# A change to a kernel

A Trainium2 kernel in raw Bass. Each change is traced through the code before it is run; then its result is given, and at the end why.

## The inputs

From the reference program:

~~~python
D_MODEL = 1024
BATCH = 1
SEQ = 1024
DEPTH = 1
HEAD_DIM = 64
N_HEADS_DIL = 8
N_HEADS_NA = 8
D_DIL = N_HEADS_DIL * HEAD_DIM
D_NA = N_HEADS_NA * HEAD_DIM
D_MIX = D_DIL + D_NA
DIL_PATTERNS = ((128, 1), (512, 4), (2048, 16))
DIL_BLOCK = 64
GRID_W = 64
NA_KH = 8
NA_KW = 16
NA_QCB = NA_KW
NA_KCB = 2 * NA_KW
D_FF = 2816
N_MOD = 9
DEEPNORM_ALPHA = (2.0 * DEPTH) ** 0.25
DEEPNORM_BETA = (8.0 * DEPTH) ** -0.25
LN_EPS = 1e-5
NEG_INF = -1e30
kernel_name = "hybrid_dilated_neighbourhood_macaron_encoder"
_drawn_inputs = setup_inputs
def setup_inputs(seed: int = 0) -> dict:
    key = jax.random.key(seed)
    ks = jax.random.split(key, 20)
    f32 = jnp.float32
    L, D = DEPTH, D_MODEL
    def nrm(k, shape, scale):
        return jax.random.normal(k, shape, f32) * scale
    x = nrm(ks[0], (BATCH, SEQ, D), 1.0)
    c = nrm(ks[1], (BATCH, D), 1.0)
    w_ada = nrm(ks[2], (L, D, N_MOD * D), D ** -0.5)
    b_ada = nrm(ks[3], (L, N_MOD * D), 0.02)
    ffn1_w_gate = nrm(ks[4], (L, D, D_FF), D ** -0.5 * DEEPNORM_BETA)
    ffn1_w_up = nrm(ks[5], (L, D, D_FF), D ** -0.5 * DEEPNORM_BETA)
    ffn1_w_down = nrm(ks[6], (L, D_FF, D), D_FF ** -0.5 * DEEPNORM_BETA)
    qk_a = nrm(ks[7], (L, D, 2 * D_DIL), D ** -0.5)
    v_a = nrm(ks[8], (L, D, D_DIL), D ** -0.5 * DEEPNORM_BETA)
    qk_b = nrm(ks[9], (L, D, 2 * D_NA), D ** -0.5)
    v_b = nrm(ks[10], (L, D, D_NA), D ** -0.5 * DEEPNORM_BETA)
    w_in = jnp.concatenate([qk_a, v_a, qk_b, v_b], axis=-1)
    rpb = nrm(ks[11], (L, N_HEADS_NA, 2 * NA_KH - 1, 2 * NA_KW - 1), 0.1)
    w_out = nrm(ks[12], (L, D_MIX, D), D_MIX ** -0.5 * DEEPNORM_BETA)
    ffn2_w_gate = nrm(ks[13], (L, D, D_FF), D ** -0.5 * DEEPNORM_BETA)
    ffn2_w_up = nrm(ks[14], (L, D, D_FF), D ** -0.5 * DEEPNORM_BETA)
    ffn2_w_down = nrm(ks[15], (L, D_FF, D), D_FF ** -0.5 * DEEPNORM_BETA)
    ln_g = 1.0 + nrm(ks[16], (L, 3, D), 0.02)
    ln_b = nrm(ks[17], (L, 3, D), 0.02)
    return {"x": x, "c": c, "w_ada": w_ada, "b_ada": b_ada,
            "ffn1_w_gate": ffn1_w_gate, "ffn1_w_up": ffn1_w_up, "ffn1_w_down": ffn1_w_down,
            "w_in": w_in, "rpb": rpb, "w_out": w_out,
            "ffn2_w_gate": ffn2_w_gate, "ffn2_w_up": ffn2_w_up, "ffn2_w_down": ffn2_w_down,
            "ln_g": ln_g, "ln_b": ln_b}
def setup_inputs(seed=0):
    import zlib
    import numpy as np
    out = dict(_drawn_inputs(seed))
    spreads = {}
    factors = {'b_ada': 8.0, 'rpb': 8.0}
    for name, (base, spread) in spreads.items():
        noise = np.random.default_rng([zlib.crc32(name.encode()), seed]).standard_normal(out[name].shape)
        drawn = base * np.exp(spread * noise) if base else spread * noise
        out[name] = __import__('jax').numpy.asarray(drawn.astype(out[name].dtype))
    for name, factor in factors.items():
        out[name] = (out[name] * factor).astype(out[name].dtype)
    return out
~~~

## The kernel

This version passes the check below. Parts that the changes do not touch are left out, as marked.

~~~python
import math
from contextlib import ExitStack
import concourse.bass as bass
import concourse.mybir as mybir
import numpy as np
F32 = mybir.dt.float32
F32R = mybir.dt.float32r
ALU = mybir.AluOpType
ACT = mybir.ActivationFunctionType
AX = mybir.AxisListType
P = 128
S = 1024
D = 1024
F = 2816
N_MOD = 9
KT = D // P
TT = S // P
NB = 512
HALVES = S // NB
FC = F // P
PAIRS = FC // 2
EARLY = 6
M_LATER = (2 * PAIRS + EARLY) * 256
M_FIRST = N_MOD * D - M_LATER
ALPHA = 2.0 ** 0.25
EPS = 1e-5
HD = 64
# ... lines 28 to 30 left out
CL = 4
CQ = P // CL
CK = S // CL
BAND = 256
BAND_W = 384
CLS_W = CK + CK - CQ
A_W = BAND_W + CLS_W
# ... lines 38 to 42 left out
QR, QC = 8, 16
KH, KW = 8, 16
KR, KC = 12, 32
B_K = KR * KC
CBS = COLS // QC
RBS = ROWS // QR
RC = 4
TAB_R, TAB_W = 23, 64
# ... lines 51 to 66 left out
        at = (h % 2) * A_W
# ... lines 68 to 87 left out
    def ps(self, name, shape, dt=F32):
        return self.stack.enter_context(self.nc.psum_tensor(name, shape, dt))
    def sem(self, name):
        return self.nc.alloc_semaphore(name=name)
def modulation_phase(nc, top, c, w_ada, b_ada, ident_in, rpb, mods, ident, cs, tab, mod_col, x, acc, nrm):
    n = 4
    cw = M_FIRST // n
    tw = cw // 4
    rows = M_FIRST // P
    in_ld, w_ld = top.sem("m_in_ld"), [top.sem(f"m_w_ld{b}") for b in range(n)]
    x_ld = [top.sem(f"m_x_ld{t}") for t in range(TT)]
    b_ld, grid_ld, summed = top.sem("m_b_ld"), top.sem("m_grid_ld"), top.sem("m_summed")
# ... lines 100 to 104 left out
    with ExitStack() as st:
# ... lines 106 to 173 left out
        def _(dve):
# ... lines 175 to 180 left out
            def normalise(g):
                for t in (2 * g, 2 * g + 1):
                    dve.wait_ge(x_ld[t], 16)
                    ln.statistics(dve, acc[:, t, :], t)
                ln.coefficients(dve, g)
            for i in range(n):
                dve.wait_ge(mm_done, i + 1)
                for j in range(4):
                    at = cw * i + tw * j
# ... lines 190 to 202 left out
class Normaliser:
    def __init__(self, nc, top, a, tag, groups=((0, 1), (2, 3), (4, 5), (6, 7))):
        self.nc, self.groups = nc, groups
        self.sm = a.sb(tag + "_sm", [P, TT, 20])
        self.eps = a.sb(tag + "_eps", [P, 1])
        self.small, self.eps_set = top.sem(tag + "_small"), top.sem(tag + "_eps_set")
        self.var_done, self.std_done, self.coef_done = (top.sem(f"{tag}_{n}") for n in ("var", "std", "coef"))
        self.normed = top.sem(tag + "_normed")
        self.count = 0
    def chained(self, dve, ins):
        self.count += 1
        ins.then_inc(self.small, 1)
        dve.wait_ge(self.small, self.count)
    def statistics(self, dve, of, t):
        nc, s_ = self.nc, self.sm[:, t, :]
        if t == 0:
# ... lines 219 to 225 stand in the diff
        if g == 0:
            act.wait_ge(self.eps_set, 1)
        for t in self.groups[g]:
            nc.scalar.activation(self.sm[:, t, 14:15], self.sm[:, t, 13:14], ACT.Sqrt,
                                 bias=self.eps[:, 0:1]).then_inc(self.std_done, 1)
    def coefficients(self, dve, g):
        nc = self.nc
        first, last = self.groups[g][0], self.groups[g][-1]
        mean, var, std, y_, a_, b_, r, nb = (self.sm[:, first:last + 1, i] for i in range(12, 20))
        dve.wait_ge(self.std_done, last + 1)
        self.chained(dve, nc.vector.reciprocal(y_, std))
        self.chained(dve, nc.vector.scalar_tensor_tensor(a_, var, EPS, y_, ALU.add, ALU.mult))
        self.chained(dve, nc.vector.scalar_tensor_tensor(b_, a_, -0.5, y_, ALU.mult, ALU.mult))
        self.chained(dve, nc.vector.scalar_tensor_tensor(r, b_, 1.5, y_, ALU.add, ALU.mult))
        nc.vector.scalar_tensor_tensor(nb, mean, -1.0, r, ALU.mult, ALU.mult).then_inc(self.coef_done, 1)
    def normalise(self, act, to, of, t):
        act.wait_ge(self.coef_done, [t in g for g in self.groups].index(True) + 1)
        self.nc.scalar.activation(to, of, ACT.Identity, bias=self.sm[:, t, 19:20],
                                  scale=self.sm[:, t, 18:19]).then_inc(self.normed, 1)
class Leaving:
    ON_POOL = 2
    def __init__(self, nc, top, a, tag, acc, rows, lng, lnb, out=None):
        self.nc, self.acc, self.rows, self.lng, self.lnb, self.out = nc, acc, rows, lng, lnb, out
        self.ln = Normaliser(nc, top, a, tag + "_leave")
        self.bc_ld, self.gained, self.stored = (top.sem(f"{tag}_leave_{n}") for n in ("bc_ld", "gained", "stored"))
# ... lines 251 to 266 left out
        nc, acc, rows = self.nc, self.acc, self.rows
# ... lines 268 to 274 left out
    def normalise(self, act):
        for g in range(TT // 2):
            self.ln.root(act, g)
            for t in (2 * g, 2 * g + 1):
                self.ln.normalise(act, self.acc[:, t, :], self.acc[:, t, :], t)
    def summed(self, dve, t):
        self.ln.statistics(dve, self.acc[:, t, :], t)
        if t % 2 == 0 and t > 0:
            self.ln.coefficients(dve, t // 2 - 1)
# ... lines 284 to 290 left out
    def shift(self, dve, t):
        nc, acc = self.nc, self.acc
        if t < TT - 1:
            dve.wait_ge(self.gained, t + 1)
        else:
            dve.wait_ge(self.ln.normed, TT)
            nc.vector.tensor_tensor(acc[:, t, :], acc[:, t, :], self.rows[:, 0, :], ALU.mult).then_inc(self.gained_v, 1)
            dve.wait_ge(self.gained_v, 1)
        nc.vector.tensor_tensor(acc[:, t, :], acc[:, t, :], self.rows[:, 1, :], ALU.add).then_inc(self.shifted_v, 1)
def boundary_phase(nc, top, tag, acc, mod_col, ident, ut_hi, ut_lo, enter, nrm=None, store=None, prefetch=None,
                   loaded=(), split_first=None, begin=None, mods=None):
    def sem(name):
        return top.sem(f"{tag}_{name}")
# ... lines 304 to 307 left out
    w_hi, w_lo = sem("w_hi"), sem("w_lo")
# ... lines 309 to 311 left out
    MB = 4
# ... lines 313 to 439 left out
class Region:
    def __init__(self, nc, base):
        self.nc, self.base, self.end = nc, base, base
# ... lines 443 to 446 left out
    def at(self, name, shape, offset, dt=F32):
        return self.nc.alloc_sbuf_tensor_at(name, shape, dt, offset=self.base + offset)
NU_F = 2 * PAIRS
HK = KT // 2
SLOT = HK * NB
B11, B21, T1, T2, B22, T3, T4 = range(7)
MOVING = {1: B11, 2: B21, 5: T1, 6: T2, 3: B22, 7: T3, 4: T4}
RING = 8
# ... lines 455 to 461 stand in the diff
        seq += [(j, 2), (j, 5), (j, 6), (j, 3), (j, 7)]
        if j + 1 < NU_F:
            seq.append((j + 1, 1))
        seq.append((j, 4))
    return seq
class FfnMemory:
# ... lines 468 to 474 stand in the diff
        at_aw = m.end - base
        if ada:
            self.aw = m.sb(tag + "_aw", [P, HK, 256])
# ... lines 478 to 506 stand in the diff
        return top.sem(f"{tag}_{name}")
    seq = product_order()
    at = {x: PLAIN + n for n, x in enumerate(seq)}
    N = PLAIN + len(seq)
    W_ALL = N - SPARE
    S_ALL = 4 * (NU_F - 2)
    gate_v, up_v = (w.rearrange("(k p) n -> p k n", p=P) for w in weights[:2])
    down_v = weights[2].rearrange("(f p) n -> p f n", p=P)
# ... lines 515 to 522 left out
    def prod(x):
        return blk(4 + x)
# ... lines 525 to 534 left out
    raw_ld, p_st = [sem(f"raw_ld{i}") for i in range(2)], [sem(f"p_st{i}") for i in range(4)]
# ... lines 536 to 538 left out
    t_done, t_hi, t_lo = sem("t_done"), sem("t_hi"), sem("t_lo")
# ... lines 540 to 549 stand in the diff
    if ada is not None:
        cs, w_ada, b_ada, mods = ada
        arow = mem.arow
        aws = (mem.aw[:, :, :], flat[:, 8:10, :].rearrange("p b n -> p (b n)").rearrange("p (k n) -> p k n", k=HK))
        a_ld, b_ld, a_st = ([sem(f"{x}{i}") for i in range(2)] for x in ("a_ld", "b_ld", "a_st"))
        a_mm, a_part, a_row = sem("a_mm"), sem("a_part"), sem("a_row")
    with ExitStack() as st:
        ps = Parts(nc, st).ps(tag + "_ps", [P, 8, NB])
        ln = None if ready else Normaliser(nc, top, mem.small, tag + "_in")
        lv = Normaliser(nc, top, mem.small, tag + "_lv", ((0, 1), (2, 3), (4, 5), (6,), (7,)))
        block = st.enter_context(nc.Block())
        XB, YB, ZB = (0, 3), (1, 4), (2, 5)
        TURN = (6, 7, 2, 5)
# ... lines 563 to 580 left out
        def op_at(j, i):
# ... lines 582 to 589 stand in the diff
            return step_of(2 * c + 1) + 2
        @block.sync
        def _(sp):
            def load(j):
                q = j // 2
                if 2 <= j < 4:
                    sp.wait_ge(w_lo, 2 * j + 2)
                elif j >= 4:
                    sp.wait_ge(w_lo, op_at(j - 2, 4) + 1)
                    sp.wait_ge(s_done, 4 * (j - 3))
# ... lines 600 to 635 stand in the diff
                for t in range(TT):
                    sp.dma_start(keep[P * t:P * t + P, :], acc[:, t, :]).then_inc(kept, 16)
# ... lines 638 to 669 stand in the diff
                        sp.wait_ge(shifted_p, t + 1)
# ... lines 671 to 681 left out
        def _(pool):
            pool.wait_ge(mod_done[1], HK)
            for k in range(HK):
# ... lines 685 to 691 left out
                nc.gpsimd.tensor_tensor(t_sum(T3, k), b22(k), b12(k), ALU.subtract).then_inc(t_done, 1)
                pool.wait_ge(lo_b, k + 1)
                pool.wait_ge(t_done, summed_at(T1, k))
                nc.gpsimd.tensor_tensor(b22(k), b22(k), t_sum(T1, k), ALU.subtract).then_inc(t_done, 1)
            pool.wait_ge(t_done, summed_at(T2, HK - 1))
            for k in range(HK):
# ... lines 698 to 703 stand in the diff
                a11, a12, a21, a22 = r[:, 0:HK, 0:P], r[:, HK:KT, 0:P], r[:, 0:HK, P:2 * P], r[:, HK:KT, P:2 * P]
                for x, (i, of, with_, how) in enumerate(((5, a21, a22, ALU.add), (6, sums[:, 0], a11, ALU.subtract),
                                                         (3, a12, sums[:, 1], ALU.subtract),
                                                         (7, a11, a21, ALU.subtract))):
                    if j >= 3:
                        pool.wait_ge(w_lo, op_at(j - 1, i) + 1)
# ... lines 710 to 723 stand in the diff
                act.wait_ge(tr_done, y + 1)
                k = (y if y < KT else half1(y))
                m = 16 * j_mod + k
                shift, scale = mod_col[:, m:m + 1], mod_col[:, m + 8:m + 9]
                to = b1m[:, k // HK, k % HK, :] if y < KT else b22(k % HK)
                nc.scalar.activation(to, ps[:, TURN[y % 4], :], ACT.Identity, bias=shift,
# ... lines 730 to 818 left out
            for k in range(HK):
                modulate(KT + 2 * k + 1)
                act.wait_ge(mod_done[0], HK + k + 1)
                nc.scalar.copy(uh[:, T4, k, :], b12(k)).then_inc(hi_a, 1)
                act.wait_ge(mod_done[1], HK + k + 1)
                nc.scalar.copy(uh[:, B22, k, :], b22(k)).then_inc(hi_b, 1)
# ... lines 825 to 828 left out
            plain_out(4)
# ... lines 830 to 844 stand in the diff
                if RING + 4 <= n < PLAIN:
                    if n == RING + 4:
                        act.wait_ge(mm, RING + HK)
# ... lines 848 to 854 left out
                if ada is not None:
                    if n == PLAIN + 1:
                        load_ada(1)
                    for h in range(2, 2 * ROUNDS):
                        if n == step_of(h - 2) + 2:
                            act.wait_ge(a_mm, h - 1)
                            load_ada(h)
                    for c in range(ROUNDS):
                        if n == row_step(c) + 2:
# ... lines 864 to 883 stand in the diff
            lv.root(act, 3)
            lv.root(act, 4)
        @block.vector
        def _(dve):
            def modulate(y):
# ... lines 889 to 891 left out
                shift, scale = mod_col[:, m:m + 1], mod_col[:, m + 8:m + 9]
                to = b1m[:, k // HK, k % HK, :] if y < KT else b12(k)
# ... lines 894 to 916 left out
            def out_of_banks(j, i):
                s = j % 2
                if i == 2:
                    combine(j, 0, c11, YB[s], t1_out, t_(j, 0), at[j, 2])
                if i == 3:
                    combine(j, 1, c12, ZB[s], t2_out, t_(j, 2), at[j, 3])
                if i == 7:
                    combine(j, 2, c22, XB[s], t5_out, t_(j, 1), at[j, 7])
                if i == 4 and j % 2:
# ... lines 926 to 939 stand in the diff
                    dve.wait_ge(done, u + 1)
                    dve.wait_ge(silu_d, 3 * (q - 1) + x + 1)
                    nc.vector.tensor_tensor(to, to, sil(x), ALU.mult).then_inc(pr, 1)
            if ln is not None:
                for t in range(TT // 2):
                    ln.statistics(dve, acc[:, t, :], t)
# ... lines 946 to 980 left out
            def modulation(c):
                dve.wait_ge(a_mm, 2 * c + 2)
                dve.wait_ge(b_ld[c % 2], 16 * (c // 2 + 1))
                if c >= 2:
                    dve.wait_ge(a_st[c % 2], 16 * (c // 2))
                row = arow[0:1, c % 2, :]
                nc.vector.tensor_tensor(row, ps[0:1, 6 + c % 2, 0:AW], arow[32:33, c % 2, :],
                                        ALU.add).then_inc(a_part, 1)
                for j in range(1, 4):
# ... lines 990 to 1002 stand in the diff
                    lo(n + LEAD - SPARE)
                if n == RING + 4:
                    dve.wait_ge(mm, RING + HK)
# ... lines 1006 to 1012 left out
                    out_of_banks(*seq[n - 1 - PLAIN])
# ... lines 1014 to 1062 stand in the diff
                for i in range(2):
                    cols = slice(NB * i, NB * i + NB)
                    nc.vector.scalar_tensor_tensor(acc[:, t, cols], acc[:, t, cols], mean, mem.rows[:, 0, cols],
                                                   ALU.subtract, ALU.mult).then_inc(gained_v, 1)
                for i in range(2):
                    cols = slice(NB * i, NB * i + NB)
                    dve.wait_ge(gained_v, 2 * (t - 6) + i + 1)
                    nc.vector.scalar_tensor_tensor(acc[:, t, cols], acc[:, t, cols], r, mem.rows[:, 1, cols],
                                                   ALU.mult, ALU.add).then_inc(shifted_v, 1)
        @block.tensor
        def _(pe):
            def turn(y):
# ... lines 1075 to 1079 left out
                for g in range(TT // 2):
                    done = nc.tensor.transpose(ps[:, TURN[y % 4], P * g:P * g + P],
                                               nrm[y // KT][:, g, P * k:P * k + P], ident[:, :])
                done.then_inc(tr_done, 1)
            def multiply(bank, o, high, low, fresh, closed):
                wh, wl = op(o)
                for k in range(HK):
                    for m, (l, r) in enumerate(((wh, high), (wh, low), (wl, high))):
                        done = nc.tensor.matmul(ps[:, bank, :], l[:, k, :], r[:, k, :],
# ... lines 1089 to 1133 left out
            def modulate(h):
# ... lines 1135 to 1140 left out
                for j in range(4):
                    k = HK * (h % 2) + j
                    done = nc.tensor.matmul(ps[32 * j:32 * j + 1, 6 + c % 2, 0:AW], cs[:, k:k + 1], aws[h % 2][:, j, :],
# ... lines 1144 to 1158 left out
            def bank_free(b):
                if b < 3:
                    pe.wait_ge((c21_s, c11, c12)[b], (PAIRS - 1, NU_F - 3, NU_F - 3)[b])
                elif b < 6:
                    pe.wait_ge((pr, c11, c12)[b - 3], (4 * PAIRS, NU_F - 2, NU_F - 2)[b - 3])
                else:
# ... lines 1165 to 1192 stand in the diff
    return ([(P * n, 1) for n in NAT] + [(o, 1) for o in OFFS]
            + [(CL * P * c + r, CL) for r in range(CL) for c in range(2)])
# ... lines 1195 to 1219 left out
def attention_phase(nc, top, tag, w_in, w_at, w_next, y_at, ut_hi, ut_lo, scratch, ident, bias_in, tab, y_t,
                    weights, pj, begun, ahead=None):
    dil = tag == "a"
    NC = 4 if dil else 3
    W = NC * P
    HT = TT // HALVES
    NV = A_VT if dil else (ROWS // RC) * CBS
    VB = 4
# ... lines 1228 to 1233 left out
    def sem(name):
        return top.sem(f"{tag}_{name}")
    w_ld, b_ld, w_hi, w_lo = sem("w_ld"), sem("b_ld"), sem("w_hi"), sem("w_lo")
# ... lines 1237 to 1248 left out
        sm = a.sb(tag + "_sm", [P, 2, 4])
# ... lines 1250 to 1593 left out
def output_projection_phase(nc, top, w_out, y_t, h_t, ut_hi, ut_lo, acc, w, gates, lng, lnb):
    y_ld = [top.sem(f"o_y_ld{b}") for b in range(2)]
    w_ld = [top.sem(f"o_w_ld{b}") for b in range(2)]
    h_ld, scaled = top.sem("o_h_ld"), top.sem("o_scaled")
    y_hi, y_lo, w_hi, w_lo = top.sem("o_y_hi"), top.sem("o_y_lo"), top.sem("o_w_hi"), top.sem("o_w_lo")
    mm, out = top.sem("o_mm"), top.sem("o_out")
    NT = TT * HALVES
    BANKS = 8
# ... lines 1602 to 1606 left out
        ps = a.ps("o_ps", [P, BANKS, NB])
# ... lines 1608 to 1676 left out
def kernel_program(nc, x, c, w_ada, b_ada, g1, u1, d1, w_in, rpb, w_out, g2, u2, d2, ln_g, ln_b,
# ... lines 1678 to 1684 left out
    with ExitStack() as st:
        top = Parts(nc, st)
# ... lines 1687 to 1689 left out
        acc = top.sb("acc", [P, TT, D])
        base = -(-nc.sbuf_base // 32) * 32
        def gate(j):
            return mods[:, (3 * j + 2) * D:(3 * j + 3) * D]
        def first_values(k, wh, wl, pj, ut_hi, ut_lo):
            for n, (l, r) in enumerate(((wh, ut_hi), (wh, ut_lo), (wl, ut_hi))):
# ... lines 1696 to 1702 stand in the diff
                    start(mem.nrm)
            with nc.cleanup_on_exit():
                ffn_phase(nc, top, tag, mem, weights, j, gate(j), 0.5, acc, mod_col, ident, hid, h_in, ada,
                          ln_g[0, j:j + 1, :], ln_b[0, j:j + 1, :], out, start is not None, keep)
# ... lines 1707 to 1750 left out
    arrays.update(identity=np.eye(P, dtype=np.float32), dilated_bias=dilated_bias(),
                  window_masks=window_masks())
# ... lines 1753 to 1762 left out
~~~

## The check

Each version is built for the chip and then run in the instruction-level simulator with its race detector on. The run must end, and the outputs must be finite and agree with the reference within bounds. A version can fail by a data race, a semaphore race, a deadlock, NaN or inf, wrong values, a read of memory that it has not written, or a refusal by the build. The simulator fills memory that was never written with NaN and refuses most reads of bytes that still belong to an earlier tile.

## Change 1, to the kernel above

~~~diff
--- before.py
+++ after.py
@@ -219,7 +219,11 @@
             nc.vector.memset(self.eps[:, :], EPS).then_inc(self.eps_set, 1)
         nc.vector.bn_stats(s_[:, 0:6], of[:, 0:NB])
         self.chained(dve, nc.vector.bn_stats(s_[:, 6:12], of[:, NB:D]))
-        nc.vector.bn_aggr(s_[:, 12:14], s_[:, 0:12]).then_inc(self.var_done, 1)
+        self.both(t)
+    def half(self, dve, of, t, i):
+        self.chained(dve, self.nc.vector.bn_stats(self.sm[:, t, 6 * i:6 * i + 6], of[:, NB * i:NB * i + NB]))
+    def both(self, t):
+        self.nc.vector.bn_aggr(self.sm[:, t, 12:14], self.sm[:, t, 0:12]).then_inc(self.var_done, 1)
     def root(self, act, g):
         nc = self.nc
         act.wait_ge(self.var_done, self.groups[g][-1] + 1)
@@ -455,7 +459,17 @@
 LEAD = 5
 PLAIN = 16
 SPARE = PLAIN - RING
-LAST = 3
+BL = 4 * NB
+KD = PAIRS
+ND = 7 * KD
+DSLOT = 6
+DRING = 4
+LAST = 4
+A11, A12, A22, S1, S2, S3, S4 = range(7)
+DOWN_A = (A11, A12, S2, S1, S4, S3, A22)
+X_BANKS, Y_BANKS = (0, 1, 2, 6), (3, 4, 5, 7)
+IN_X = (True, False, True, False, False, True, True)
+OPENS, CLOSES = (0, 1, 3), (1, 4, 6)
 def product_order():
     seq = [(2, 1)]
     for j in range(2, NU_F):
@@ -468,7 +482,6 @@
     def __init__(self, nc, tag, base, ada):
         m = Region(nc, base)
         self.raw = m.sb(tag + "_raw", [P, 2, KT, 2 * P])
-        at_a = m.end - base
         self.ops = [m.sb(tag + "_ops0", [P, 2, 4, HK, P], F32R), None]
         at_s = m.end - base
         self.sums = m.sb(tag + "_sums", [P, 4, HK, P])
@@ -478,29 +491,27 @@
             self.arow = m.sb(tag + "_arow", [33, 2, 256])
         else:
             m.sb(tag + "_space", [P, D])
-        self.small = m
-        at_small, m.end = m.end, m.end + (672 if ada else 1344)
         at_l = m.end - base
         self.ul = m.sb(tag + "_ul", [P, 7, HK, NB], F32R)
         at_h = m.end - base
         self.uh = m.sb(tag + "_uh", [P, 7, HK, NB], F32R)
         self.ops[1] = m.sb(tag + "_ops1", [P, 2, 4, HK, P], F32R)
-        self.top = m.end
-        m.end = at_small
+        self.small = m
         self.nrm = [m.at(tag + "_nrm0", [P, TT // 2, D], at_h + 4 * SLOT * 5),
                     m.at(tag + "_nrm1", [P, TT // 2, D], at_h + 4 * SLOT * 2)]
         self.b1m = m.at(tag + "_b1m", [P, 2, HK, NB], at_l + 4 * SLOT * 5)
-        self.wd = m.at(tag + "_wd", [P, 2, 2, D], 0)
-        self.hd = m.at(tag + "_hd", [P, 2, 2, NB], at_s)
+        n_l, n_h = at_l // BL, at_h // BL
+        self.blocks = m.at(tag + "_blocks", [P, n_h + 36, NB], 0)
+        self.t2 = [n_l + 8 + k for k in range(KD)]
+        self.t1 = [n_l + 19 + k if k < 9 else n_h + k - 1 for k in range(KD)]
+        self.t3 = [8 + k if k < 8 else n_h + 2 + k for k in range(KD)]
+        self.slots = [2 * s if s < 4 else at_s // BL + 2 * (s - 4) for s in range(DSLOT)]
+        self.dh = m.at(tag + "_dh", [P, DRING, 2, NB], at_h, F32R)
+        self.dl = m.at(tag + "_dl", [P, DRING, 2, NB], at_l, F32R)
+        self.tb = m.at(tag + "_tb", [P, 8, NB], at_h + 16 * BL)
         self.gates = m.at(tag + "_gates", [P, D], at_aw)
-        self.rows = m.at(tag + "_rows", [P, 2, D], at_h + 4 * SLOT * 6)
-        self.ev = m.at(tag + "_ev", [P, 4, NB], at_h + 4 * SLOT * 5)
-        whole = (0, 2, 3)
-        part = (2 * SLOT // 2, 3 * SLOT // 2, 4 * SLOT)
-        self.wdh = [m.at(f"{tag}_wdh{i}", [P, 2, D], at_h + 4 * SLOT * whole[i], F32R) for i in range(3)]
-        self.wdl = [m.at(f"{tag}_wdl{i}", [P, 2, D], at_l + 4 * SLOT * whole[i], F32R) for i in range(3)]
-        self.hdh = [m.at(f"{tag}_hdh{i}", [P, 2, NB], at_h + 4 * part[i], F32R) for i in range(3)]
-        self.hdl = [m.at(f"{tag}_hdl{i}", [P, 2, NB], at_l + 4 * part[i], F32R) for i in range(3)]
+        self.ev = m.at(tag + "_ev", [P, 4, NB], at_h + 24 * BL)
+        self.rows = m.at(tag + "_rows", [P, 2, D], at_h + 28 * BL)
 def ffn_phase(nc, top, tag, mem, weights, j_mod, gate, resid, acc, mod_col, ident, hid, h_in, ada, lng, lnb, out,
               ready, keep):
     def sem(name):
@@ -540,10 +551,12 @@
     s_done, w_hi, w_lo, mm = sem("s_done"), sem("w_hi"), sem("w_lo"), sem("mm")
     t1_out, t5_out, t2_out, silu_d, silu_p = sem("t1"), sem("t5"), sem("t2"), sem("silu"), sem("silu_p")
     c11, c12, c22, c21_s, pr = sem("c11"), sem("c12"), sem("c22"), sem("c21_s"), sem("pr")
-    wd_ld, hd_ld = [sem(f"wd_ld{i}") for i in range(2)], [sem(f"hd_ld{i}") for i in range(2)]
+    sum_st, mixed = [sem(f"sum_st{i}") for i in range(4)], sem("mixed")
     g_ld, g_half, h_ld = sem("g_ld"), sem("g_half"), [sem(f"h_ld{t}") for t in range(TT)]
-    wd_hi, wd_lo, hd_hi, hd_lo = sem("wd_hi"), sem("wd_lo"), sem("hd_hi"), sem("hd_lo")
-    d_mm, d_gated, d_out, bc_ld, gained = sem("d_mm"), sem("d_gated"), sem("d_out"), sem("bc_ld"), sem("gained")
+    d_ld, tw_ld = [sem(f"d_ld{i}") for i in range(DSLOT)], [sem(f"tw_ld{i}") for i in range(4)]
+    tw, t4_done, d_hi, d_lo = sem("tw"), sem("t4"), sem("d_hi"), sem("d_lo")
+    t_out, c_out, d_mm, d_gated = sem("t_out"), sem("c_out"), sem("d_mm"), sem("d_gated")
+    d_out, bc_ld, gained = sem("d_out"), sem("bc_ld"), sem("gained")
     shifted_p, shifted_v, gained_v, stored = sem("shifted_p"), sem("shifted_v"), sem("gained_v"), sem("stored")
     AW = 256
     ROUNDS = (N_MOD * D - M_FIRST) // AW
@@ -582,8 +595,31 @@
             return at[j, i] - SPARE
         def half1(y):
             return (y - KT) // 2 + HK * (y % 2)
-        def group(n):
-            return n // PAIRS, n % PAIRS
+        def stage(n):
+            return n // KD, n % KD
+        def steps_done(n):
+            r, k = stage(n)
+            return r * (KD + 3) + k + (4 if k == KD - 1 else 1)
+        def tile_done(r, t):
+            last = KD - 1 if r < 6 else KD - LAST
+            return r * (KD + 3) + last + t + 1
+        def loads_of(n):
+            return 2 if stage(n)[0] in (0, 1, 4, 6) else 1
+        def landed(n):
+            return 16 * sum(loads_of(m) for m in range(n % DSLOT, n + 1, DSLOT))
+        def weight_block(n):
+            r, k = stage(n)
+            return (mem.t2[k], mem.slots[n % DSLOT] + 1, mem.t2[k], mem.t1[k], mem.slots[n % DSLOT] + 1, mem.t3[k],
+                    mem.slots[n % DSLOT] + 1)[r]
+        def one(b):
+            return mem.blocks[:, b, :]
+        def operands(n):
+            a, b = sorted((mem.slots[n % DSLOT], weight_block(n)))
+            return mem.blocks[:, a:b + 1:b - a, :]
+        def held(n):
+            return 0 if mem.slots[n % DSLOT] < weight_block(n) else 1
+        def bank(r, t):
+            return (X_BANKS if IN_X[r] else Y_BANKS)[t]
         def step_of(h):
             return PLAIN + 1 + 12 * h // 5
         def row_step(c):
@@ -600,36 +636,38 @@
                 view = gate_v if j % 2 == 0 else up_v
                 sp.dma_start(raw[:, j % 2], view[:, :, 2 * P * q:2 * P * q + 2 * P]).then_inc(raw_ld[j % 2], 16)
             def store_hidden(q):
-                order = (0, 3, 1, 2) if q == 0 else range(4)
-                for n, x in enumerate(order):
-                    c, half = ((0, 0), (0, 1), (1, 1), (1, 0))[x]
+                for n, x in enumerate((0, 3, 1, 2) if q == 0 else range(4)):
+                    if x == 1:
+                        continue
                     sp.wait_ge(pr, 4 * q + n + 1)
-                    sp.dma_start(hid[2 * q + c, :, NB * half:NB * half + NB], prod(x)).then_inc(p_st[x], 16)
-            def load_down(n):
-                if n == 0:
-                    sp.wait_ge(w_lo, op_at(NU_F - 2, 4) + 1)
-                    sp.wait_ge(s_done, S_ALL - 4)
-                elif n == 1:
-                    sp.wait_ge(w_lo, W_ALL)
-                    sp.wait_ge(s_done, S_ALL)
+                    sp.dma_start(hid[(A11, None, A22, A12)[x], q], prod(x)).then_inc(p_st[x], 16)
+            def store_sums(q):
+                for n, x in enumerate((2, 1, 0, 3)):
+                    sp.wait_ge(mixed, 4 * q + n + 1)
+                    sp.dma_start(hid[(S2, S3, S1, S4)[x], q], prod(x)).then_inc(sum_st[x], 16)
+            def load_hidden(n):
+                r, k = stage(n)
+                x = (0, 3, 0, 2, 3, 1, 2)[r]
+                sp.wait_ge((p_st if r in (0, 1, 6) else sum_st)[x], 16 * (k + 1))
+                sp.dma_start(one(mem.slots[n % DSLOT]), hid[DOWN_A[r], k]).then_inc(d_ld[n % DSLOT], 16)
+            def load_down(to, c, half, k):
+                return sp.dma_start(one(to), down_v[:, 2 * k + c, NB * half:NB * half + NB])
+            def load_weight(n):
+                r, k = stage(n)
+                if r == 0:
+                    load_down(mem.t2[k], 0, 0, k).then_inc(d_ld[n % DSLOT], 16)
+                elif r in (1, 6):
+                    load_down(mem.slots[n % DSLOT] + 1, 1, 0, k).then_inc(d_ld[n % DSLOT], 16)
+                elif r == 4:
+                    load_down(mem.slots[n % DSLOT] + 1, 1, 1, k).then_inc(d_ld[n % DSLOT], 16)
+            def load_mixed(e):
+                k = e // 2
+                if k >= 4:
+                    sp.wait_ge(tw, 3 * (k - 4) + 3)
+                if e % 2 == 0:
+                    load_down(mem.t1[k], 0, 1, k).then_inc(tw_ld[k % 4], 16)
                 else:
-                    sp.wait_ge(wd_lo, n - 1)
-                p = n % PAIRS
-                sp.dma_start(mem.wd[:, n % 2], down_v[:, 2 * p:2 * p + 2, :]).then_inc(wd_ld[n % 2], 16)
-            def load_hidden(n):
-                g, p = group(n)
-                if n == 0:
-                    sp.wait_ge(w_lo, op_at(NU_F - 1, 6) + 1)
-                    sp.wait_ge(s_done, S_ALL)
-                elif n == 1:
-                    sp.wait_ge(w_lo, W_ALL)
-                else:
-                    sp.wait_ge(hd_lo, n - 1)
-                if g == 0:
-                    for x in range(4):
-                        sp.wait_ge(p_st[x], 16 * (p + 1))
-                sp.dma_start(mem.hd[:, n % 2], hid[2 * p:2 * p + 2, :, NB * g:NB * g + NB].rearrange("c p n -> p c n")
-                             ).then_inc(hd_ld[n % 2], 16)
+                    load_down(mem.t3[k], 1, 1, k).then_inc(tw_ld[k % 4], 16)
             load(0)
             load(1)
             if keep is not None:
@@ -638,32 +676,52 @@
             for j in range(NU_F):
                 if j + 2 < NU_F:
                     load(j + 2)
+                if j % 2 == 0 and j >= 2:
+                    store_sums(j // 2 - 1)
                 if j == NU_F - 2:
-                    load_down(0)
+                    sp.wait_ge(w_lo, op_at(NU_F - 2, 4) + 1)
+                    sp.wait_ge(s_done, S_ALL - 4)
+                    load_hidden(0)
+                    load_hidden(1)
                 if j == NU_F - 1:
-                    load_hidden(0)
-                    load_down(1)
-                    load_hidden(1)
+                    sp.wait_ge(w_lo, W_ALL)
+                    sp.wait_ge(s_done, S_ALL)
+                    sp.wait_ge(mm, at[NU_F - 1, 5] + 1)
+                    load_weight(0)
+                    load_weight(1)
+                    for n in (2, 3):
+                        load_hidden(n)
+                        load_weight(n)
+                    sp.wait_ge(mm, at[NU_F - 1, 6] + 1)
+                    for n in (4, 5):
+                        load_hidden(n)
+                        load_weight(n)
                 if j % 2:
                     store_hidden(j // 2)
-            for x in range(4):
-                sp.wait_ge(p_st[x], 16 * PAIRS)
-            if ada is not None:
-                sp.wait_ge(a_st[0], 32)
-                sp.wait_ge(a_st[1], 32)
-                sp.wait_ge(a_mm, 2 * ROUNDS)
             sp.wait_ge(mm, N)
-            for n in range(2, 2 * PAIRS):
-                load_down(n)
+            for n in range(DSLOT, ND):
+                sp.wait_ge(d_lo, n - DSLOT + 1)
                 load_hidden(n)
-                if n == 2:
+                load_weight(n)
+                if n < DSLOT + 2 * KD:
+                    load_mixed(n - DSLOT)
+                if n == 8:
+                    store_sums(PAIRS - 1)
+                if n == 12:
+                    if ada is not None:
+                        sp.wait_ge(a_st[0], 32)
+                        sp.wait_ge(a_st[1], 32)
+                        sp.wait_ge(a_mm, 2 * ROUNDS)
                     sp.dma_start(mem.gates[:, :], gate.broadcast_to([P, D])).then_inc(g_ld, 16)
-                if n == 3:
+                if n == 27:
+                    for x in range(4):
+                        sp.wait_ge(sum_st[x], 16 * PAIRS)
+                if 28 <= n < 28 + TT:
+                    t = n - 28
+                    sp.dma_start(acc[:, t, :], h_in[P * t:P * t + P, :]).then_inc(h_ld[t], 16)
+                if n == 28 + TT:
                     for i, row in enumerate((lng, lnb)):
                         sp.dma_start(mem.rows[:, i, :], row.broadcast_to([P, D])).then_inc(bc_ld, 16)
-                if 3 <= n < 3 + TT:
-                    t = n - 3
-                    sp.dma_start(acc[:, t, :], h_in[P * t:P * t + P, :]).then_inc(h_ld[t], 16)
             if out is not None:
                 for t in range(TT):
                     if t < 6:
@@ -698,6 +756,18 @@
                 if k % 2 == 0:
                     pool.wait_ge(t_lo, t_at[T3, 2 + k // 2] + 1)
                 nc.gpsimd.tensor_tensor(t_sum(T4, k), b1m[:, 1, k, :], t_sum(T2, k), ALU.subtract).then_inc(t_done, 1)
+            def mix_hidden(q):
+                pool.wait_ge(pr, 4 * q + 4)
+                pool.wait_ge(p_st[2], 16 * (q + 1))
+                nc.gpsimd.tensor_tensor(prod(2), prod(1), prod(2), ALU.add).then_inc(mixed, 1)
+                pool.wait_ge(mixed, 4 * q + 1)
+                nc.gpsimd.tensor_tensor(prod(1), prod(0), prod(1), ALU.subtract).then_inc(mixed, 1)
+                pool.wait_ge(mixed, 4 * q + 2)
+                pool.wait_ge(p_st[0], 16 * (q + 1))
+                nc.gpsimd.tensor_tensor(prod(0), prod(2), prod(0), ALU.subtract).then_inc(mixed, 1)
+                pool.wait_ge(mixed, 4 * q + 3)
+                pool.wait_ge(p_st[3], 16 * (q + 1))
+                nc.gpsimd.tensor_tensor(prod(3), prod(3), prod(0), ALU.subtract).then_inc(mixed, 1)
             for j in range(2, NU_F):
                 pool.wait_ge(raw_ld[j % 2], 16 * (j // 2 + 1))
                 r = raw[:, j % 2]
@@ -710,14 +780,48 @@
                     if x in (1, 2):
                         pool.wait_ge(s_done, 4 * (j - 2) + x)
                     nc.gpsimd.tensor_tensor(sums[:, x], of, with_, how).then_inc(s_done, 1)
-            pool.wait_ge(g_ld, 16)
-            nc.gpsimd.tensor_scalar(mem.gates[:, :], mem.gates[:, :], resid, 1.0, ALU.mult, ALU.mult).then_inc(g_half, 1)
-            pool.wait_ge(bc_ld, 32)
-            for t in range(6):
+                if j % 2:
+                    mix_hidden((j - 3) // 2)
+            mix_hidden(PAIRS - 1)
+            def mix_weights(k):
+                t1, t2, t3 = one(mem.t1[k]), one(mem.t2[k]), one(mem.t3[k])
+                pool.wait_ge(tw_ld[k % 4], 32 * (k // 4 + 1))
+                pool.wait_ge(d_lo, k + 1)
+                nc.gpsimd.tensor_tensor(t3, t3, t1, ALU.subtract).then_inc(tw, 1)
+                pool.wait_ge(tw, 3 * k + 1)
+                nc.gpsimd.tensor_tensor(t1, t1, t2, ALU.subtract).then_inc(tw, 1)
+                pool.wait_ge(tw, 3 * k + 2)
+                nc.gpsimd.tensor_tensor(t2, t3, t2, ALU.add).then_inc(tw, 1)
+            def fourth(k):
+                n = 6 * KD + k
+                b = one(mem.slots[n % DSLOT] + 1)
+                pool.wait_ge(d_ld[n % DSLOT], landed(n))
+                pool.wait_ge(tw, 3 * k + 3)
+                nc.gpsimd.tensor_tensor(b, b, one(mem.t2[k]), ALU.subtract).then_inc(t4_done, 1)
+            def gain(t):
                 pool.wait_ge(lv.normed, t + 1)
                 nc.gpsimd.tensor_tensor(acc[:, t, :], acc[:, t, :], mem.rows[:, 0, :], ALU.mult).then_inc(gained, 1)
+            def shift(t):
                 pool.wait_ge(gained, t + 1)
                 nc.gpsimd.tensor_tensor(acc[:, t, :], acc[:, t, :], mem.rows[:, 1, :], ALU.add).then_inc(shifted_p, 1)
+            for k in range(KD):
+                mix_weights(k)
+                if k == 4:
+                    pool.wait_ge(g_ld, 16)
+                    nc.gpsimd.tensor_scalar(mem.gates[:, :], mem.gates[:, :], resid, 1.0, ALU.mult,
+                                            ALU.mult).then_inc(g_half, 1)
+            pool.wait_ge(bc_ld, 32)
+            for k in range(KD):
+                fourth(k)
+                if k >= 2 and k % 3 == 2:
+                    gain(k // 3)
+                if k >= 3 and k % 3 == 0:
+                    shift(k // 3 - 1)
+            gain(3)
+            shift(3)
+            for t in (4, 5):
+                gain(t)
+                shift(t)
         @block.scalar
         def _(act):
             def modulate(y):
@@ -830,15 +934,23 @@
             plain_out(5)
             for k in range(HK):
                 sum_hi(T2, k)
-            def split_down(n):
-                act.wait_ge(wd_ld[n % 2], 16 * (n // 2 + 1))
-                if n >= 3:
-                    act.wait_ge(d_mm, 8 * (n - 2))
+            def down_hi(n):
+                r, k = stage(n)
+                if n >= DRING:
+                    act.wait_ge(d_mm, steps_done(n - DRING))
                 else:
-                    act.wait_ge(mm, (at[NU_F - 1, 2], at[NU_F - 1, 5], at[NU_F - 1, 3])[n] + 1)
-                nc.scalar.copy(mem.wdh[n % 3][:, :, :], mem.wd[:, n % 2]).then_inc(wd_hi, 1)
-                act.wait_ge(hd_ld[n % 2], 16 * (n // 2 + 1))
-                nc.scalar.copy(mem.hdh[n % 3][:, :, :], mem.hd[:, n % 2]).then_inc(hd_hi, 1)
+                    act.wait_ge(mm, at[NU_F - 1, 1 if n < 2 else 2] + 1)
+                act.wait_ge(d_ld[n % DSLOT], landed(n))
+                if r in (2, 3, 5):
+                    act.wait_ge(tw, 3 * k + (3, 2, 0, 1)[r - 2])
+                if r == 6:
+                    act.wait_ge(t4_done, k + 1)
+                nc.scalar.copy(mem.dh[:, n % DRING], operands(n)).then_inc(d_hi, 1)
+            def copy_out(r, x, t):
+                act.wait_ge(d_mm, tile_done(r, t))
+                if r == 3:
+                    act.wait_ge(c_out, t + 1)
+                nc.scalar.copy(mem.tb[:, x + t, :], ps[:, bank(r, t), :]).then_inc(t_out, 1)
             for n in range(RING + 3, N + 1):
                 if n + LEAD < N:
                     hi(n + LEAD - SPARE)
@@ -864,20 +976,18 @@
                             store_row(c)
                             if c + 2 < ROUNDS:
                                 load_b(c + 2)
-                if n == N - 3:
-                    split_down(0)
-            split_down(1)
-            for n in range(2, 2 * PAIRS):
-                split_down(n)
-                if n == PAIRS + 3:
+            for n in range(ND):
+                down_hi(n)
+                for r, x in ((0, 0), (2, 4), (3, 0)):
+                    if n == KD * (r + 1) + 2:
+                        for t in range(4):
+                            copy_out(r, x, t)
+                if n == 62:
                     lv.root(act, 0)
-                if n == PAIRS + 4:
-                    lv.normalise(act, acc[:, 0, :], acc[:, 0, :], 0)
-                    lv.normalise(act, acc[:, 1, :], acc[:, 1, :], 1)
                     lv.root(act, 1)
-                if n == PAIRS + 5:
-                    lv.normalise(act, acc[:, 2, :], acc[:, 2, :], 2)
-                    lv.normalise(act, acc[:, 3, :], acc[:, 3, :], 3)
+                if n in (64, 65):
+                    for t in (2 * (n - 64), 2 * (n - 64) + 1):
+                        lv.normalise(act, acc[:, t, :], acc[:, t, :], t)
             lv.root(act, 2)
             for t in (4, 5):
                 lv.normalise(act, acc[:, t, :], acc[:, t, :], t)
@@ -926,14 +1036,14 @@
                     q = j // 2
                     dve.wait_ge(mm, at[j, 4] + 1)
                     dve.wait_ge(c21_s, q)
-                    dve.wait_ge(p_st[3], 16 * q)
+                    dve.wait_ge(sum_st[3], 16 * q)
                     nc.vector.tensor_tensor(prod(3), sil(3), ps[:, XB[s], :], ALU.mult).then_inc(pr, 1)
             def combine(j, x, done, bank, t_out, t_in, mm_at):
                 q, u = j // 2, j - 2
                 dve.wait_ge(mm, mm_at + 1)
                 dve.wait_ge(t_out, u + 1)
                 if j % 2:
-                    dve.wait_ge(p_st[x], 16 * q)
+                    dve.wait_ge(sum_st[x], 16 * q)
                 to = prod(x) if j % 2 else sil(x)
                 nc.vector.tensor_tensor(to, t_in, ps[:, bank, :], ALU.add).then_inc(done, 1)
                 if j % 2:
@@ -990,13 +1100,10 @@
                     dve.wait_ge(a_part, 3 * c + j)
                     nc.vector.tensor_tensor(row, ps[32 * j:32 * j + 1, 6 + c % 2, 0:AW], row,
                                             ALU.add).then_inc(a_part if j < 3 else a_row, 1)
-            def split_down(n):
-                dve.wait_ge(wd_hi, n + 1)
-                nc.vector.tensor_tensor(mem.wdl[n % 3][:, :, :], mem.wd[:, n % 2], mem.wdh[n % 3][:, :, :].bitcast(F32),
-                                        ALU.subtract).then_inc(wd_lo, 1)
-                dve.wait_ge(hd_hi, n + 1)
-                nc.vector.tensor_tensor(mem.hdl[n % 3][:, :, :], mem.hd[:, n % 2], mem.hdh[n % 3][:, :, :].bitcast(F32),
-                                        ALU.subtract).then_inc(hd_lo, 1)
+            def down_lo(n):
+                dve.wait_ge(d_hi, n + 1)
+                nc.vector.tensor_tensor(mem.dl[:, n % DRING], operands(n), mem.dh[:, n % DRING].bitcast(F32),
+                                        ALU.subtract).then_inc(d_lo, 1)
             c = 0
             for n in range(RING + 3, N + 1):
                 if n + LEAD < N:
@@ -1014,49 +1121,72 @@
                 if ada is not None and c < ROUNDS and n == row_step(c):
                     modulation(c)
                     c += 1
-                if n == N - 3:
-                    split_down(0)
-            split_down(1)
-            def add_down(t):
-                g = t // 4
-                for i in range(2):
-                    b = 2 * (t % 4) + i
-                    if g == 0:
-                        dve.wait_ge(d_mm, 8 * (PAIRS - 1) + b + 1)
-                    else:
-                        dve.wait_ge(d_mm, 8 * (2 * PAIRS - LAST) + b + 1)
-                    nc.vector.tensor_tensor(mem.ev[:, 2 * (t % 2) + i, :], ps[:, b, :], mem.gates[:, NB * i:NB * i + NB],
-                                            ALU.mult).then_inc(d_gated, 1)
-                dve.wait_ge(h_ld[t], 16)
-                for i in range(2):
-                    cols = slice(NB * i, NB * i + NB)
-                    dve.wait_ge(d_gated, 2 * t + i + 1)
-                    nc.vector.scalar_tensor_tensor(acc[:, t, cols], acc[:, t, cols], ALPHA, mem.ev[:, 2 * (t % 2) + i, :],
-                                                   ALU.mult, ALU.add).then_inc(d_out, 1)
-            def summed(t):
-                dve.wait_ge(d_out, 2 * t + 2)
-                lv.statistics(dve, acc[:, t, :], t)
-            for n in range(2, 2 * PAIRS):
-                split_down(n)
-                if n == PAIRS + 1:
-                    dve.wait_ge(g_half, 1)
+                if n == N - 2:
+                    down_lo(0)
+                if n == N - 1:
+                    down_lo(1)
+            def add_up(r, t):
+                dve.wait_ge(d_mm, tile_done(r, t))
+                dve.wait_ge(t_out, t + (None, 1, None, None, 5, 9)[r])
+                nc.vector.tensor_tensor(mem.ev[:, t, :], mem.tb[:, t + (4 if r == 4 else 0), :], ps[:, bank(r, t), :],
+                                        ALU.add).then_inc(c_out, 1)
+            def weigh(r, t):
+                half = 1 if r in (4, 5) else 0
+                dve.wait_ge(c_out, t + (None, 1, None, None, 5, 9)[r])
+                nc.vector.tensor_tensor(mem.ev[:, t, :], mem.ev[:, t, :], mem.gates[:, NB * half:NB * half + NB],
+                                        ALU.mult).then_inc(d_gated, 1)
+            def residual(r, t):
+                x = (None, 0, None, None, 1, 2, 3)[r]
+                half = 1 if r in (4, 5) else 0
+                of = acc[:, t if r < 5 else 4 + t, NB * half:NB * half + NB]
+                dve.wait_ge(d_gated, 4 * x + t + 1)
+                nc.vector.scalar_tensor_tensor(of, of, ALPHA, mem.ev[:, t, :], ALU.mult, ALU.add).then_inc(d_out, 1)
+            for n in range(2, ND):
+                down_lo(n)
+                for r in (1, 4, 5):
+                    if n == KD * (r + 1) + 2:
+                        for t in range(4):
+                            add_up(r, t)
+                    if n == KD * (r + 1) + 3:
+                        if r == 1:
+                            dve.wait_ge(g_half, 1)
+                        for t in range(4):
+                            weigh(r, t)
+                if n in (36, 37):
+                    for t in (2 * (n - 36), 2 * (n - 36) + 1):
+                        dve.wait_ge(h_ld[t], 16)
+                        residual(1, t)
+                if n == 59:
                     for t in range(4):
-                        add_down(t)
-                if n == PAIRS + 2:
+                        residual(4, t)
+                if n in (60, 61):
+                    for t in (2 * (n - 60), 2 * (n - 60) + 1):
+                        dve.wait_ge(d_out, 4 + t + 1)
+                        lv.statistics(dve, acc[:, t, :], t)
+                if n == 63:
+                    lv.coefficients(dve, 0)
+                    lv.coefficients(dve, 1)
+                if n == 70:
                     for t in range(4):
-                        summed(t)
-                if n == PAIRS + 3:
-                    lv.coefficients(dve, 0)
-                if n == PAIRS + 4:
-                    lv.coefficients(dve, 1)
-            for t in (4, 5):
-                add_down(t)
-                summed(t)
-            lv.coefficients(dve, 2)
+                        dve.wait_ge(h_ld[4 + t], 16)
+                        residual(5, t)
+                if n == 71:
+                    for t in range(4):
+                        dve.wait_ge(d_out, 8 + t + 1)
+                        lv.half(dve, acc[:, 4 + t, :], 4 + t, 1)
             dve.wait_ge(bc_ld, 32)
-            for t in (6, 7):
-                add_down(t)
-                summed(t)
+            for t in range(4, TT):
+                dve.wait_ge(d_mm, tile_done(6, t - 4))
+                nc.vector.tensor_tensor(mem.ev[:, t - 4, :], ps[:, bank(6, t - 4), :], mem.gates[:, 0:NB],
+                                        ALU.mult).then_inc(d_gated, 1)
+                residual(6, t - 4)
+                dve.wait_ge(d_out, 8 + t + 1)
+                lv.half(dve, acc[:, t, :], t, 0)
+                lv.both(t)
+                if t == 5:
+                    lv.coefficients(dve, 2)
+                if t < 6:
+                    continue
                 lv.coefficients(dve, t - 3)
                 dve.wait_ge(lv.coef_done, t - 2)
                 mean, r = lv.sm[:, t, 12:13], lv.sm[:, t, 18:19]
@@ -1165,28 +1295,29 @@
                     if ada is not None:
                         pe.wait_ge(a_row, ROUNDS)
             def down(n, tiles):
-                pe.wait_ge(wd_lo, n + 1)
-                pe.wait_ge(hd_lo, n + 1)
-                g, p = group(n)
-                for b in [2 * t + i for t in tiles for i in range(2)]:
-                    if p == 0 and g == 0:
-                        bank_free(b)
-                    elif p == 0:
-                        pe.wait_ge(d_gated, b + 1)
-                    t = b // 2
-                    for c in range(2):
-                        for m, (l, r) in enumerate(((mem.hdh, mem.wdh), (mem.hdh, mem.wdl), (mem.hdl, mem.wdh))):
-                            done = nc.tensor.matmul(ps[:, b, :], l[n % 3][:, c, P * t:P * t + P],
-                                                    r[n % 3][:, c, NB * (b % 2):NB * (b % 2) + NB],
-                                                    start=p == 0 and c == 0 and m == 0,
-                                                    stop=p == PAIRS - 1 and c == 1 and m == 2)
-                    if n < 2 * PAIRS - LAST or n == 2 * PAIRS - 1:
+                r, k = stage(n)
+                pe.wait_ge(d_lo, n + 1)
+                left, right, x = (mem.dh, mem.dh, mem.dl), (mem.dh, mem.dl, mem.dh), held(n)
+                for t in tiles:
+                    if k == 0:
+                        if r < 2:
+                            bank_free(bank(r, t))
+                        elif r in (2, 4, 5):
+                            pe.wait_ge(t_out, t + (1, None, 9, 5)[r - 2])
+                        else:
+                            pe.wait_ge(c_out, t + (1 if r == 3 else 9))
+                    for m in range(3):
+                        done = nc.tensor.matmul(ps[:, bank(r, t), :], left[m][:, n % DRING, x, P * t:P * t + P],
+                                                right[m][:, n % DRING, 1 - x, :],
+                                                start=r in OPENS and k == 0 and m == 0,
+                                                stop=r in CLOSES and k == KD - 1 and m == 2, skip_group_check=True)
+                    if k == KD - 1 or (t == 3 and n < ND - LAST):
                         done.then_inc(d_mm, 1)
-            for n in range(2 * PAIRS - LAST):
+            for n in range(ND - LAST):
                 down(n, range(4))
-            for tiles in ((0, 1), (2,), (3,)):
-                for n in range(2 * PAIRS - LAST, 2 * PAIRS):
-                    down(n, tiles)
+            for t in range(4):
+                for n in range(ND - LAST, ND):
+                    down(n, (t,))
 def band_start(t):
     return min(max(P * t - HD, 0), S - BAND)
 def value_tiles_a():
@@ -1696,7 +1827,7 @@
                 nc.tensor.matmul(pj[:, 0, :], l[:, k, 2, :], r[:, k, 0:NB], start=(k == 0 and n == 0),
                                  stop=(k == KT - 1 and n == 2))
         def ffn(tag, weights, j, ada, start, h_in, keep, out):
-            hid = nc.dram_tensor(tag + "_hidden", [FC, P, S], F32, kind="Internal").ap()
+            hid = nc.dram_tensor(tag + "_hidden", [7, PAIRS, P, NB], F32, kind="Internal").ap()
             mem = FfnMemory(nc, tag, base, ada is not None)
             if start is not None:
                 with nc.cleanup_on_exit():
~~~

### Trace

1. The diff, in order.
 - `statistics` hands its `bn_aggr` to a new `both`, and `half` is added.
 - New constants set KD=11, ND=77, DSLOT=6, DRING=4, plus bank and stage tables.
 - `FfnMemory` gets a block view and overlays; `small` moves to the end.
 - New semaphores are sum_st, mixed, d_ld, tw_ld, tw, t4, d_hi, d_lo, t_out and c_out.
 - SP stores seven hidden operands and streams 77 stages.
 - Pool mixes hidden blocks and weights; ACT and DVE split high and low parts and combine tiles.
 - PE runs seven products over X banks (0,1,2,6) and Y banks (3,4,5,7).
 - `hid` becomes [7, 11, P, 512].

2. Space. With ada: raw is 8 blocks of 2048 B, ops0 8, sums 4, aw 2, arow 1, so n_l=23. ul is 28, so n_h=51; uh ends at 79 and ops1 at 87. `blocks` has n_h+36=87, exactly the end. Only the order of `small` changes, so the total does not grow. Without ada n_l=22 and n_h=50, also whole blocks.

3. Do overlays meet? Slots are blocks 0-7 and 16-19; t3 is 8-15 and n_h+10..12; t2 is n_l+8..18; t1 is n_l+19..27 and n_h+8,9. dh is n_h+0..7, dl n_l+0..7, tb n_h+16..23, ev 24..27, rows 28..31, gates 20-21. All are disjoint.

4. Early loads. Stages 0 and 1 put hidden blocks into raw[0] after `S_ALL - 4` and the w_lo wait. t2[0..3] cover T1 of ul, after product (21,5); t2[4..5] cover T2, after (21,6). dh[0..1] cover B11 after (21,1), dh[2..3] B21 after (21,2). The rest follows `sp.wait_ge(mm, N)`.

5. Algebra. prod(0..3) are A11, A21, A22, A12 by the old (c, half) tuple. The mix gives S1=A21+A22, S3=A11-A21, S2=S1-A11, S4=A12-S2. `mix_weights` gives T3=B22-B12, T1=B12-B11, T2=T3+B11, and `fourth` gives B21-T2, the negative of T4. X holds P1, then P1+P6, then +P7, then minus P4. Y holds P2, then P5+P3. C11, C12, C22 and C21 come out right, and the output halves (0 for r=1,6; 1 for r=4,5) match.

6. Counts. d_mm gains 10+4=14 per stage group, matching KD+3. In the last group seven increments come before n=73, then four, matching `tile_done(6, t)` = 84+7+t+1. t_out runs 1-4, 5-8, 9-12 for r=0,2,3, and c_out likewise for r=1,4,5; the PE waits (1, 1, 9, 5, 9) agree. `landed(0)`=32 covers both DMAs of stage 0. `operands` slices two blocks exactly; with slot 16 and t3[k]=8+k, `held` gives 1.

7. Could the split deadlock? DVE calls `down_lo(0)` at n=N-2=154, while ACT calls `down_hi(0)` after its loop to 156. The last row store is at row_step(27)+2=153, fed by DVE at 151, so printed lines do not close a cycle. ACT's other tail lines are left out. At r=6, PE stage 66 waits c_out 9 from DVE n=68; from PE, `down_hi(68)` needs only the steps of stage 64, so this moves. `root(0)` and `root(1)` at ACT n=62 follow DVE statistics at n=60,61, and coefficients come at 63.

8. Could the SP block itself on the sums? At j=2q it waits for mix q-1, done by Pool after unit 2q+1's sums, whose raw load SP issued at j=2q-1. The hidden stores of q-1 went out at j=2q-1. No cycle.

9. Now the reuse of prod(0). Pool writes S2 into it, raising mixed to 4q+3, then executes `tensor_tensor(prod(3), prod(3), prod(0), ALU.subtract)`, which reads prod(0) and raises mixed to 4q+4. What holds DVE's next write of prod(0)? `combine(j, 0, ...)` waits mm, t1_out and `sum_st[0] >= 16 * q`. For q=1 (j=3): sum_st[0]=16 needs the S2 store, which SP issues after mixed 3. Mixed 4 is not part of that chain. SP waits for mixed 4 only afterwards, before storing prod(3).

10. Is there another chain to mixed 4? Pool's s_done increments after mix 0 belong to unit 4. When DVE handles (3,2) at n=at+1, its low splits have reached n+LEAD=at+6, which is (3,4); (4,1) is the one before. Those operands are raw slices; unit 4's sums enter first with (4,5). The raw load of unit 4 is issued by SP at j=2, before `store_sums(0)`. The PE product (3,2) consumes operands that do not depend on the mix, and t1_out follows product (3,1). The lines of `hi` and `lo` are left out, but nothing printed reaches mixed 4. The suspicion stands: Pool's read of prod(0) and DVE's rewrite are unordered, for every q from 1 to 10.

11. The sibling buffers. prod(2) is read by the S2 instruction, and DVE rewrites it at i=7 after having waited sum_st[0], which implies mixed 3. prod(1) is read only by S1 and its store once written as S3. prod(3) waits sum_st[3], which implies mixed 4. Only prod(0) lacks cover. The S2 store takes about 2 µs by the Trainium skill's DMA page, so the subtraction usually ends first and values would stay right; duration is not order.

12. Other new accesses. `fourth` waits d_ld and tw, and `down_hi` waits t4_done. X-bank copies by ACT are held from PE by t_out, and Y reads by c_out. `load_mixed` reuses tw_ld only after tw 3(k-4)+3. These close.

13. Forecast: arithmetic, counts and space hold. The one fault is the unordered Pool read against the DVE write of prod(0), present on every schedule as a missing edge, though late in practice. A race report is the likeliest first failure; the remaining doubt is an ordering edge in the omitted lines.

Verdict before the run: it fails with a data race (chance of passing: 40 in 100).

### Result

The version failed with a data race.

~~~text
RaceCondition: Single-core race (core 0)
WRITE(acc) without proper synchronization with prior op READ(acc) which is Pool instruction #33, but this WRITE is only synchronized with Pool instructions through #32.
Prior Instruction I-1044 :  PL TensorTensor wait:S[f1_p_st3]>=16 out=[dt.float32@acc_set+3584:[[8192, 128], [1, 512]]] in=[dt.float32@acc_set+3584:[[8192, 128], [1, 512]], dt.float32@acc_set+2048:[[8192, 128], [1, 512]]] op=AluOpType.subtract  update:S[f1_mixed]++1
Current Instruction I-2972 : DVE TensorTensor wait:S[f1_sum_st0]>=16 out=[dt.float32@acc_set+2048:[[8192, 128], [1, 512]]] in=[dt.float32@acc_set+6656:[[8192, 128], [1, 512]], dt.float32@f1_ps_set+2048:[[4096, 128], [1, 512]]] op=AluOpType.add  update:S[f1_c11]++1
~~~

## Trying a fix

Steps 9 and 10 found this. Pool instruction #33, I-1044, is the fourth mix: it subtracts prod(0), at acc_set+2048, from prod(3), at +3584. DVE I-2972 is `combine` with x=0, rewriting prod(0) after only f1_sum_st0 >= 16. That store follows mixed 3, so it covers Pool through #32. The wait before that store must cover mixed 4 too.

~~~diff
--- before.py
+++ after.py
@@ -644,5 +644,5 @@
             def store_sums(q):
                 for n, x in enumerate((2, 1, 0, 3)):
-                    sp.wait_ge(mixed, 4 * q + n + 1)
+                    sp.wait_ge(mixed, 4 * q + (1, 2, 4, 4)[n])
                     sp.dma_start(hid[(S2, S3, S1, S4)[x], q], prod(x)).then_inc(sum_st[x], 16)
             def load_hidden(n):
~~~

The store behind `sum_st[0]` now starts after mixed 4q+4, so DVE's wait for 16q covers the last Pool read, in every round; prod(2) is rewritten later in DVE order and is covered too. Pool's fourth mix needs only stores that SP has already issued, so no cycle appears and no count changes. The remaining doubt is a second fault that this race hid, in the 77 streamed stages or where left-out lines matter. Chance of passing: 71 in 100.

The patched version passed the check.

The run confirms that the patched wait closes the race and that no second fault shows in the simulator; the patched version was not run on a chip. The patch cures the fault: the S2 store now follows the last Pool read, so `sum_st[0]` covers it. It gives up the overlap of that store with the fourth mix, which only reads `prod(0)`. No part of the change is undone.

## Why change 1 failed

The deciding rule is in the code and the message: a store's semaphore covers that store and what its issuing engine had waited for before it, not a later reader of the same bytes. In the earlier kernel the same `combine` waited `p_st[x]`, and the printed lines there show no Pool read of `prod(0)`, only the store to `hid`.

A chip has no such edge either. Pool's subtraction also waits `p_st[3]`, so it can start late and read the new product, making S4 wrong.

The trace in hindsight. The forecast was right, by the true cause. Step 9 decided it; step 10 searched for another chain and found none, resting in part on the left-out `hi` and `lo` lines. The message settles that doubt for q = 1: synchronized only through #32.

Step 12 is false in "and Y reads by c_out". The Y banks of r = 3 are read by ACT in `copy_out(3, 0, t)` and held from PE at r = 4 by `t_out` t + 9, as step 6 itself counts. DVE's X reads of r = 5 are held by `c_out` t + 9. The accesses are still covered. Step 11 is false in that `prod(1)` is "read only by S1 and its store": the S3 instruction, `nc.gpsimd.tensor_tensor(prod(1), prod(0), prod(1), ALU.subtract)`, reads it too. It raises `mixed` to 4q+2, which the store behind `sum_st[1]` waits for, so that buffer is still covered. Step 4 is false in "The rest follows `sp.wait_ge(mm, N)`": the hidden blocks of stages 2 to 5 go into raw[1] and `sums` before that wait. They are covered by SP's earlier waits for `w_lo` at `W_ALL` and `s_done` at `S_ALL`.

Step 7 left ACT's omitted tail lines open; the patched version's pass settles that they cause no deadlock in the simulator. No second fault was named, and none showed.

To carry over. When a change makes another engine read a buffer that is also stored by DMA, check that the next write is ordered after the completion of every such read, by its own wait or by any chain of waits; a store's completion covers that store and what its issuing engine had waited for before it, not a later reader.
